# A change to a kernel

A Trainium2 kernel in raw Bass. Each change is traced through the code before it is run; then its result is given, and at the end why.

## The inputs

From the reference program:

~~~python
D_MODEL = 1024
BATCH = 1
SEQ = 256
DEPTH = 1
HEAD_DIM = 64
SWA_HEADS = 8
SWA_KV_HEADS = 2
SWA_WINDOW = 128
SWA_BLOCK = 128
RNN_WIDTH = D_MODEL
RNN_BLOCKS = 16
RNN_BLOCK_WIDTH = RNN_WIDTH // RNN_BLOCKS
RNN_CONV = 4
RGLRU_C = 8.0
MOBA_HEADS = 8
MOBA_BLOCK = 256
MOBA_TOPK = 3
NUM_BUCKETS = 32
MAX_DISTANCE = 2048
D_FF = 2816
FFN_CONV = 3
RMS_EPS = 1e-6
NEG_INF = -1e30
N_BRANCH = 3
SWA_Q = SWA_HEADS * HEAD_DIM
SWA_KV = SWA_KV_HEADS * HEAD_DIM
MOBA_W = MOBA_HEADS * HEAD_DIM
IN_WIDTHS = (SWA_Q, SWA_KV, SWA_KV, RNN_WIDTH, RNN_WIDTH, MOBA_W, MOBA_W, MOBA_W, N_BRANCH * D_MODEL)
IN_OFFSETS = tuple(sum(IN_WIDTHS[:i + 1]) for i in range(len(IN_WIDTHS) - 1))
D_IN = sum(IN_WIDTHS)
D_MIX = SWA_Q + RNN_WIDTH + MOBA_W
DEPTH_2 = 2
MEM_LEN = 256
CONV_D = D_MODEL
CONV_K = 31
N_HEADS = 8
V_DIM = 2 * HEAD_DIM
QK_D = N_HEADS * 2 * HEAD_DIM
ATTN_D = N_HEADS * V_DIM
Q_BLOCK = 128
N_BUCKETS = 32
MAX_DISTANCE_2 = 128
POOL_WINDOWS = (2, 4, 8, 16)
X_HEADS = 4
def setup_inputs(seed=0):
    out = dict(first_inputs(seed))
    for name, value in second_inputs(seed + 1).items():
        if name != "x":
            out[name + "_2"] = value
    return out
def setup_inputs(seed=0):
    import zlib
    import numpy as np
    out = dict(_drawn_inputs(seed))
    spreads = {}
    factors = {'norm_mix': 5.022,
     'norm_ffn': 2.702,
     'qnorm_a': 8.0,
     'knorm_a': 8.0,
     'sinks': 8.0,
     'rnn_conv_b': 7.56,
     'rnn_gate_a_b': 8.0,
     'rnn_gate_x_b': 8.0,
     'qnorm_c': 8.0,
     'knorm_c': 8.0,
     'ffn_conv_b': 6.599,
     'conv_dw_b_2': 2.894,
     'conv_ln_b_2': 6.385,
     'attn_lam_2': 5.036}
    for name, (base, spread) in spreads.items():
        noise = np.random.default_rng([zlib.crc32(name.encode()), seed]).standard_normal(out[name].shape)
        drawn = base * np.exp(spread * noise) if base else spread * noise
        out[name] = __import__('jax').numpy.asarray(drawn.astype(out[name].dtype))
    for name, factor in factors.items():
        out[name] = (out[name] * factor).astype(out[name].dtype)
    return out
~~~

## The kernel

This version passes the check below. Parts that the changes do not touch are left out, as marked.

~~~python
import math
from contextlib import ExitStack
import concourse.bass as bass
from concourse import mybir
F32 = mybir.dt.float32
F32R = mybir.dt.float32r
ALU = mybir.AluOpType
ACT = mybir.ActivationFunctionType
AX_X = mybir.AxisListType.X
P = 128
T = 256
TT = T // P
# ... lines 13 to 33 left out
W_IN_1 = dict(qa=(0, 512), ka=(512, 128), va=(640, 128), xr=(768, 1024), yr=(1792, 1024), qc=(2816, 512),
              kc=(3328, 512), vc=(3840, 512), g=(4352, 3072))
W_IN_2 = dict(a=0, gt=1024, q=2048, k=3072, v=4096, pool=5120, gates=6144)
COL = {}
ROW_TILES = []
def _layout():
    def tile(parts):
# ... lines 41 to 43 left out
        for name, n in parts:
# ... lines 45 to 61 left out
def plan(stop=None):
    S = []
# ... lines 64 to 70 left out
    def add(kind, **k):
        S.append((kind, k))
    def gemm(w, col, kts, x, evac, ft0=0, form="F", cols=COLS, side=(), src=None, **k):
        p = dict(k, id=len(pairs), x=x, last_unit=len(units) + -(-kts // UNIT_KT) - 1, cols=cols)
        pairs.append(p)
        n = -(-kts // UNIT_KT)
        for j in range(n):
            nk = min(UNIT_KT, kts - j * UNIT_KT)
            u = dict(k, n=len(units), w=w, col=col, kt0=j * UNIT_KT, nkt=nk, x=x, ft0=ft0, form=form, cols=cols,
# ... lines 80 to 134 left out
    def x_stats(key):
        flush_residual()
        s = new_stat()
        for p in range(4):
            add("square", key=key, src="x", p=p, v=xv[0])
        add("stat", key=key, s=s)
        add("rstd", key=key, s=s, out="RX")
    def enter(key, name, at_):
        res = pending.pop() if pending else None
        for p in range(4):
# ... lines 145 to 148 left out
            add("square", key=key, src="x", p=p, v=xv[0])
        s = new_stat()
        held.extend([("stat", dict(key=key, s=s)), ("rstd", dict(key=key, s=s, out="RX"))])
    def attention(cfg, n):
        slots, subln = [], []
        if cfg in ("swa", "moba"):
            for i in range(n + 1):
                here, before = dict(cfg=cfg, i=i), dict(cfg=cfg, i=i - 1)
                slots += [([("scores", here)] if i < n else []) + ([("turn", dict(before, m=0))] if i else []),
                          ([("softmax", here)] if i < n else []) + ([("turn", dict(before, m=1))] if i else []),
                          [("pv", before)] if i else []]
            return slots
        for i in range(n + 1):
            here, before = dict(cfg=cfg, i=i), dict(cfg=cfg, i=i - 1)
            if i < n:
                slots.append([("scores", here)])
            if i:
                slots += [[("turn", dict(before, m=m))] for m in range(2 if cfg in ("swa", "moba") else 1)]
                slots[-1] += subln
            slots.append(([("softmax", here)] if i < n else []) + ([("pv", before)] if i else []))
            if i and cfg[:4] == "diff":
                subln = [("subln", dict(before, s=new_stat()))] if i % 2 == 0 else []
# ... lines 171 to 174 left out
    def residual(key, form, **k):
        xv[0] += 1
        pending.append(dict(key=key, form=form, v=xv[0], **k))
    add("setup")
    def mod_tensor(n, s):
        u = dict(n=len(units), w="w_mod", col=n * P, at=n, s=s, by="tensor", src="mod")
        units.append(u)
        return "mod", u
    def mod_vector(n, s, at_):
        steps_ = []
        for half in range(2):
            u = dict(n=len(units), w="w_mod", col=n * COLS, kt0=UNIT_KT * half, nkt=UNIT_KT, cols=COLS, half=half,
# ... lines 187 to 189 left out
        steps_.append(("mod_col", dict(turn=turns[0], at=at_, s=s)))
# ... lines 191 to 200 left out
    first_mods += on_pe + behind + [("mod_sum", dict(first=0, count=2 * NF, s=initial))]
    S += first_mods[:8]
    add("params", part=0)
    add("turn_x")
    S += first_mods[8:16]
    add("bias")
# ... lines 207 to 210 left out
    add("adapt", key="b1h", rstd="b1x", shift=0, scale=1, norm="norm_mix", after=None, v=0)
# ... lines 212 to 214 left out
    def qk_units(name, n, dst, gain):
        for j in range(n):
# ... lines 217 to 219 left out
            k = dict(dst=dst, ft=2 * j, b=b, before=normed[-3] if len(normed) > 2 else None)
            if name == "qa" and j == 1:
                add("params", part=1)
# ... lines 223 to 226 left out
            waiting.append(dict(dst=dst, ft=2 * j, gain=gain, s=s, b=b))
            if len(waiting) > 1:
                add("qk_norm", **waiting.pop(0))
    def rnn_slots():
        slots = []
        for f in range(NF + 3):
            if f < NF:
                slots.append([("rnn_conv", dict(f=f))])
            here = []
            if 2 <= f < NF + 2:
                here.append(("rnn_in", dict(f=f - 2)))
            if 1 <= f <= NF:
                here.append(("rnn_gate", dict(f=f - 1, s=new_stat())))
            if f >= 3:
                slots.append([("rnn_mult", dict(f=f - 3))])
            if here:
                slots.append(here)
        return slots + [[("rnn_sqrt", {})]] + [[("rnn_scan", dict(p=p))] for p in range(4)]
# ... lines 245 to 256 left out
            if j:
                add("gelu", ft=2 * j - 2)
        add("gelu", ft=6)
    def inputs_swa():
        qk_units("qa", 2, "qa", 0)
        qk_units("ka", 1, "ka", 1)
        gemm("w_in", W_IN_1["va"][0], NF, ("H", "b1h"), "evac_v1", form="T", cols=128, dst="va", c0=0)
        add("qk_norm", **waiting.pop(0))
    def inputs_moba():
        qk_units("qc", 2, "qc", 2)
        qk_units("kc", 2, "kc", 3)
        for j in range(2):
            z1("vc", j, "evac_v1", form="T", dst="vc", c0=j * COLS)
        add("qk_norm", **waiting.pop(0))
    def merge_ab():
        branch(0, "oa")
    def merge_b():
        split("G", "ob", "XC", half=True)
        branch(1, "ob")
    def mod_slots(chunks):
        slots, behind = [], []
        for n in chunks:
            s = new_stat()
            first, second, sums = mod_vector(n, s, 0)
            slots += [[first], [second] + behind]
            behind = [sums, ("mod_sum", dict(first=2 * n, count=2, s=s))]
        return slots + [behind]
    add("hankel", which=0, l=0, after=None)
    xy, swa_in, moba_in = collect(inputs_xy), collect(inputs_swa), collect(inputs_moba)
    moba_in = spread(moba_in, attention("swa", 4))
    moba_in.append(("hankel", dict(which=1, l=0, after=("scores", "swa", 3))))
    xr_units = 1 + max(i for i, (kind, _) in enumerate(xy) if kind == "evac_xr")
    S += xy[:xr_units]
    def oa_part():
        split("G", "oa", "qa", fts=4)
        merge_ab()
    oa = collect(oa_part)
    moba = attention("moba", 4)
    first = len(moba) * 3 // 7
    rest = xy[xr_units:] + swa_in + moba_in + spread(oa, moba[:first])
    rest = spread(rest, rnn_slots())
    rest += spread(collect(merge_b), moba[first:])
    def merge_c():
        split("G", "oc", "qc", fts=4, ft0=4)
        branch(2, "oc")
    rest += collect(merge_c)
    begin = [i for i, (kind, _) in enumerate(rest) if kind == "unit"][20]
    S += rest[:begin] + spread(rest[begin:], mod_slots(range(NF, 20)))
    split("H", "b1m", "MG", mg=("b1", 2), half=True)
    for c in range(4):
        gemm("w_out", c * COLS, NF, ("H", "b1m"), "evac_y", ft=2 * c, sq=None, yk="b1r")
    residual("b1r", "gate_mod", chunk=2)
    flush_residual()
    x_stats("b1f")
    add("adapt", key="b1g", rstd="b1f", shift=3, scale=4, norm="norm_ffn", after=readers["H"], v=xv[0])
    add("pads_f1")
    for j in range(11):
        gemm("w_up", j * COLS, NF, ("H", "b1g"), "evac_up1", j=j, val=0)
        gemm("w_up", DFF + j * COLS, NF, ("H", "b1g"), "evac_up1", j=j, val=1)
        if j:
            add("hid_split", gen="b1u", j=j - 1)
    add("hid_split", gen="b1u", j=10)
    def down():
        for c in range(4):
            gemm("w_down", c * COLS, 22, ("HID", "b1u"), "evac_y", ft=2 * c, sq=None, yk="b1s")
    S += spread(collect(down), mod_slots(range(20, 24)))
    residual("b1s", "gate_mod", chunk=5)
    if stop == "block1":
        flush_residual()
        add("finish")
        return order()
    def ffn(l, i):
        key = f"l{l}f{i}"
        enter(key, f"norm{l}", (0, 6)[i] * 8)
        for j in range(11):
            gemm("w1", j * COLS, NF, ("H", key), "evac_ffn_gate", l=l, i=i, j=j)
            gemm("w3", j * COLS, NF, ("H", key), "evac_ffn_val", l=l, i=i, j=j)
            if j:
                add("hid_split", gen=key, j=j - 1)
        add("hid_split", gen=key, j=10)
        s = new_stat()
        for c in range(4):
            gemm("w2", c * COLS, 22, ("HID", key), "evac_y", ft=2 * c, sq=s, yk=key, l=l, i=i,
                 gain=(f"norm{l}", (1, 7)[i] * 8))
            if c:
                add("ystat", s=s, c=c - 1)
        add("ystat", s=s, c=3)
        add("rstd", key=key + "y", s=s, out="RY")
        residual(key, "normed", half=True)
    def z2(l, name, j, evac, form="F", **k):
        gemm("w_in_2", W_IN_2[name] + j * COLS, NF, ("H", f"l{l}m"), evac, form=form, l=l, **k)
    def mixer(l):
        key = f"l{l}m"
        enter(key, f"norm{l}", 16)
        add("pads2", l=l, hid_unit=readers["HID"])
        def glu(js):
            for j in js:
                z2(l, "gt", j, "evac_gate", scaled=True, ft=2 * j)
                z2(l, "a", j, "evac_glu", ft=2 * j)
        def keys_values():
            add("rstd_cols", key=key, s=new_stat())
            for j in range(4):
                z2(l, "k", j, "evac_scaled", dst="k", ft=2 * j, by=1.0)
            add("hankel", which=2, l=l, after=("unit", readers["HID"]))
            for j in range(4):
                z2(l, "v", j, "evac_v2", form="T", dst="v", c0=j * COLS)
            z2(l, "q", 0, "evac_scaled", dst="q", ft=0, by=HD ** -0.5)
        def queries_pool():
            for name, j in (("pool", 3), ("pool", 2), ("q", 1), ("pool", 1), ("pool", 0), ("q", 2), ("q", 3)):
                if name == "q":
                    z2(l, "q", j, "evac_scaled", dst="q", ft=2 * j, by=HD ** -0.5)
                else:
                    z2(l, "pool", j, "evac_pool", ft=2 * j)
                    add("window", g=j, l=l)
            for g in (3, 2, 1, 0):
                for f in (2 * g, 2 * g + 1):
                    add("split", buf="G", gen=key + "p", src="pooled", f=f, ft0=0, after=readers.get("G"), v=0)
            for g in (3, 2, 1, 0):
                gemm("pool_w", 0, 2, ("G", key + "p"), "evac_pool_w", ft0=2 * g, l=l, g=g)
            merge(0, 8, "pool_o", "q", True)
        def merge(b, gate, w, gen, first):
            for c in range(4):
                z2(l, "gates", gate + c, "evac_gate", scaled=True, ft=2 * c)
                gemm(w, c * COLS, NF, ("G", key + gen), "evac_branch", l=l, ft=2 * c, first_branch=first, mg=(key, b))
        def merge_attention():
            split("G", key + "a", "q")
            merge(1, 4, "attn_o", "a", False)
        def conv(features, by):
            return [[("conv31", dict(l=l, f=f, part=part, by=by))] for f in features for part in range(CONV_PARTS)]
        glu((0,))
        by_pool, by_vector = conv(range(1, NF, 2), "pool"), conv(range(0, NF, 2), "vector")
        early = len(by_pool) * 20 // 40
        main = spread(collect(lambda: (glu((1, 2, 3)), keys_values())), by_pool[:early])
        middle = spread(collect(queries_pool), attention(f"diff{l}", 8))
        windows = 1 + max(i for i, (kind, _) in enumerate(middle) if kind == "window")
        last = collect(merge_attention)
        half = 1 + [i for i, (kind, _) in enumerate(last) if kind == "evac_branch"][0]
        main += middle[:windows] + spread(middle[windows:] + last[:half], by_pool[early:])
        S.extend(spread(main, by_vector))
        norm = [[("cln_mean", dict(l=l, s=new_stat()))], [("cln_var", dict(l=l, s=new_stat()))]]
        norm += [[("cln_out", dict(l=l, p=p))] for p in range(4)]
        S.extend(spread(last[half:], norm))
        split("G", key + "c", "TMP", half=True)
        merge(2, 0, "conv_pw", "c", False)
        split("H", key + "o", "MG", mg=(key, 2), half=True)
        s = new_stat()
        mem = f"l{l}cm"
        add("mem_load", l=l, after=("split", "H", key + "o", 7))
        for c in range(4):
            gemm("w_out_2", c * COLS, NF, ("H", key + "o"), "evac_y", ft=2 * c, sq=s, yk=key, l=l, gain=(f"norm{l}", 24))
            if c:
                add("ystat", s=s, c=c - 1)
            if c == 1:
                add("mem_turn", l=l)
            if c == 2:
                split("M", mem, "memf", col=(f"memn{l}", 0))
                for p in range(4):
                    add("square", key=mem, src="memf", p=p, v=0)
        add("ystat", s=s, c=3)
        add("rstd", key=key + "y", s=s, out="RY")
        s = new_stat()
        add("stat", key=mem, s=s)
        add("rstd", key=mem, s=s, out="RM")
        residual(key, "normed", half=False)
    def cross(l):
        key, mem = f"l{l}c", f"l{l}cm"
        enter(key, f"norm{l}", 32)
        for j in range(4):
            gemm("xattn_kv", j * COLS, NF, ("M", mem), "evac_scaled", l=l, dst="xk", ft=2 * j, by=1.0)
        add("rstd_cols", key=mem, s=new_stat())
        def values(j):
            gemm("xattn_kv", D + j * COLS, NF, ("M", mem), "evac_v2", form="T", l=l, dst="xv", c0=j * COLS)
        def queries(j):
            gemm("xattn_q", j * COLS, NF, ("H", key), "evac_scaled", l=l, dst="xq", ft=2 * j, by=(D // 4) ** -0.5)
        queries(0)
        heads = attention(f"cross{l}", 4)
        main = collect(lambda: [(values(i), queries(i + 1)) for i in range(3)])
        S.extend(spread(main, heads[:7]))
        S.extend(heads[7] + heads[8] + heads[9] + heads[10])
        values(3)
        for steps_ in heads[11:]:
            S.extend(steps_)
        split("H", key + "o", "xq")
        s = new_stat()
        for c in range(4):
            gemm("xattn_o", c * COLS, NF, ("H", key + "o"), "evac_y", ft=2 * c, sq=s, yk=key, l=l, gain=(f"norm{l}", 40))
            if c:
                add("ystat", s=s, c=c - 1)
        add("ystat", s=s, c=3)
        add("rstd", key=key + "y", s=s, out="RY")
        residual(key, "normed", half=False)
    for l in range(LAYERS):
# ... lines 449 to 463 left out
def build(nc, a, out, scratch, marks, final, stop=None):
# ... lines 465 to 476 left out
    HALFB = sb("half_gate_bias", [P, 2 * NF])
# ... lines 478 to 525 left out
    names = [f"raw_landed{i}" for i in range(RAW)] + [
# ... lines 527 to 529 left out
        "vec_split", "act_conv", "vec_conv", "pool_conv", "pool_window", "act_products", "hidden_rest", "vec_mod", "c_in", "rows_in2", "act_gelu", "vec_gelu", "pe_mod", "act_setup", "vec_setup",
        "pe_setup", "pool_setup"]
    sems = {n: ctx.enter_context(nc.semaphore(n)) for n in names}
    count = {}
    def up(name, reached=None, by=1):
        count[name] = count.get(name, 0) + by
        if reached is not None:
            marks[reached] = (name, count[name])
        return count[name]
# ... lines 539 to 564 left out
    def att(cfg, i):
        if cfg in ("swa", "moba"):
# ... lines 567 to 569 left out
            return dict(maps=2, q=[q[64 * m:64 * m + 64, i, :] for m in (0, 1)],
# ... lines 571 to 575 left out
        if cfg[:4] == "diff":
            q, k, v = o_m["q"], o_m["k"], o_m["v"]
            return dict(maps=2, q=[q[64 * m:64 * m + 64, i, :] for m in (0, 1)],
# ... lines 579 to 582 left out
        return dict(maps=1, q=[[q[:, 2 * i + f, :] for f in (0, 1)]], k=[[k[:, 2 * i + f, :] for f in (0, 1)]],
# ... lines 584 to 613 left out
    def _(sp):
# ... lines 615 to 673 left out
        sp.wait_ge(sems["act_setup"], at("otok"))
# ... lines 675 to 677 left out
    def _(pe):
        state = dict(att=None, scores=None)
# ... lines 680 to 709 left out
        def pe_params(k):
# ... lines 711 to 713 left out
            else:
                pe.wait_ge(sems["rows_in2"], at("rows2"))
                pe.wait_ge(sems["act_setup"], at("lines_read"))
# ... lines 717 to 750 left out
        def pe_bias(k):
            pe.wait_ge(sems["bias_in"], at("bias_in"))
            pe.wait_ge(sems["vec_setup"], at("relb"))
            pe.wait_ge(sems["act_setup"], at("cols", 0))
# ... lines 755 to 776 left out
        def pe_rstd_cols(k):
            stat_free(k["s"])
            src = o_c["rm"] if k["key"].endswith("cm") else RX
            pe.wait_ge(sems["act_norm"], at("rstd", k["key"]))
# ... lines 781 to 791 left out
        def pe_scores(k):
# ... lines 793 to 795 left out
            else:
                pe.wait_ge(sems["act_setup"], at("lines_read"))
# ... lines 798 to 874 left out
        def pe_cln_mean(k):
            stat_free(k["s"])
            pe.wait_ge(sems["vec_conv"], at("conv", k["l"]))
# ... lines 878 to 884 left out
            pe.wait_ge(sems["act_conv"], at("cln_sq", k["l"]))
# ... lines 886 to 914 left out
        parts = dict(unit=pe_unit, params=pe_params, turn_x=pe_turn_x, mod=pe_mod, mod_col=pe_mod_col, bias=pe_bias, stat=pe_stat, ystat=pe_ystat,
# ... lines 916 to 918 left out
        for kind, k in steps:
            if kind in parts:
                parts[kind](k)
    @block.scalar
    def _(act):
        state = dict(rq=None)
        products = [0]
        def hi(m):
            if m >= len(splits):
                return
            u = splits[m]
            act.wait_ge(*done(("landed", u["raw"])))
            if m >= SPLIT:
                act.wait_ge(sems["gemm_done"], at("unit", splits[m - SPLIT]["n"]))
            s = (slice(None), m % SPLIT, slice(0, u["nkt"]), slice(0, u["cols"]))
            act.copy(WH[s], RAWB[:, u["raw"] % RAW, 0:u["nkt"], 0:u["cols"]]).then_inc(sems["weights_rounded"], 1)
            act.wait_ge(sems["weights_rounded"], up("weights_rounded", ("rounded", m)))
        def rstd(dst, src, scale, eps, sem, name, s):
            act.activation(dst, src, ACT.Ln, bias=EPS[:, eps:eps + 1], scale=scale).then_inc(sems[sem], 1)
            act.wait_ge(sems[sem], up(sem, ("stat_read", s)))
            act.activation(dst, dst, ACT.Exp, scale=-0.5).then_inc(sems[sem], 1)
            act.wait_ge(sems[sem], up(sem, name))
        def act_setup(k):
            act.wait_ge(sems["c_in"], at("c_in"))
            act.activation(o_set["sgc"][:], o_set["c_cols"][:], ACT.Tanh, scale=0.5).then_inc(sems["act_setup"], 1)
            act.wait_ge(sems["act_setup"], up("act_setup", ("c_tanh",)))
        def act_params(k):
            act.wait_ge(sems["pe_setup"], at("rows_T", k["part"]))
            for i in ((0,) if k["part"] == 0 else range(1, len(ROW_TILES))):
                n, at_ = ROW_TILES[i][0], sum(m for m, _ in ROW_TILES[:i])
                act.copy(CT[:, at_:at_ + n], PBF[:, i * P:i * P + n]).then_inc(sems["act_setup"], 1)
                act.wait_ge(sems["act_setup"], up("act_setup", ("cols", k["part"])))
            if k["part"] == 0:
                act.activation(o_set["spt"][:, 0, :], col("lambda", 0, 8), ACT.Abs).then_inc(sems["act_setup"], 1)
                act.wait_ge(sems["act_setup"], up("act_setup"))
                act.activation(o_set["spt"][:, 0, :], o_set["spt"][:, 0, :], ACT.Exp, scale=-1.0).then_inc(sems["act_setup"], 1)
                act.wait_ge(sems["act_setup"], up("act_setup", ("sp_exp",)))
                act.mul(HALFB[:, 0:8], col("gate_a_b", 0, 8), 0.5).then_inc(sems["act_setup"], 1)
                act.wait_ge(sems["act_setup"], up("act_setup"))
                act.mul(HALFB[:, 8:16], col("gate_x_b", 0, 8), 0.5).then_inc(sems["act_setup"], 1)
                act.wait_ge(sems["act_setup"], up("act_setup", ("half_bias",)))
                act.wait_ge(sems["vec_setup"], at("lam_sum"))
                act.activation(o_set["lams"][:], o_set["lams"][:], ACT.Exp).then_inc(sems["act_setup"], 1)
                act.wait_ge(sems["act_setup"], up("act_setup", ("lam_exp",)))
        def act_bias(k):
            act.wait_ge(sems["pe_setup"], at("lines_ps"))
            for i in range(3):
                act.copy(o_set["lines"][:, i, :], PB[0:8, i, 0:LINE]).then_inc(sems["act_setup"], 1)
                act.wait_ge(sems["act_setup"], up("act_setup", ("lines_read",)))
        def act_square(k):
            p = k["p"]
            of_x = k["src"] == "x"
            squares = SQ if of_x else o_c["msq"]
            act.wait_ge(*done(("x", k["v"], p) if of_x else ("memf", k["key"][:2], p // 2)))
            act.activation(squares[:, 2 * p:2 * p + 2, :], BUF[k["src"]][:, 2 * p:2 * p + 2, :],
                           ACT.Square).then_inc(sems["act_norm"], 1)
            act.wait_ge(sems["act_norm"], up("act_norm", ("sq", k["key"], p)))
        def act_rstd(k):
            act.wait_ge(sems["pe_norm"], at("stat", k["s"]))
            rstd({"RX": RX, "RY": RY, "RM": o_c["rm"]}[k["out"]][:], STAT[:, 0:T], 1.0 / D, 0, "act_norm",
                 ("rstd", k["key"]), k["s"])
        def act_adapt(k):
            for f in range(NF):
                act.wait_ge(sems["vec_norm"], at("adapted", k["key"], f))
                if k["after"] is not None:
                    act.wait_ge(sems["gemm_done"], at("unit", k["after"]))
                act.activation(HH[:, f, :], Y[:, f, :], ACT.Identity, bias=MODC[:, 8 * k["shift"] + f:8 * k["shift"] + f + 1]).then_inc(sems["act_split"], 1)
                act.wait_ge(sems["act_split"], up("act_split", ("split_hi", "H", k["key"], f)))
        def act_split(k):
            h = xbuf(k["buf"], k["gen"])[0]
            f = k["f"]
            act.wait_ge(*done(ready_of(k)))
            if k["after"] is not None:
                act.wait_ge(sems["gemm_done"], at("unit", k["after"]))
            src = source(k)
            c = k.get("col")
            scale = 0.5 if k.get("half") else 1.0
            act.activation(h[:, k["ft0"] + f, :], src, ACT.Copy, scale=col(c[0], c[1] + f) if c else scale).then_inc(sems["act_split"], 1)
            act.wait_ge(sems["act_split"], up("act_split", ("split_hi", k["buf"], k["gen"], k["ft0"] + f)))
        def act_evac_y(k):
            act.wait_ge(sems["gemm_done"], at("unit", k["last_unit"]))
            ft = k["ft"]
            if k["sq"] is None:
                act.copy(Y[:, ft:ft + 2, :], slot(k["id"])).then_inc(sems["act_drain"], 1)
                act.wait_ge(sems["act_drain"], up("act_drain", ("evac", k["id"])))
                mark(("y", k["yk"], ft // 2), "act_drain")
                return
            act.activation(SQ[:, ft:ft + 2, :], slot(k["id"]), ACT.Square).then_inc(sems["act_drain"], 1)
            act.wait_ge(sems["act_drain"], up("act_drain", ("sqy", k["sq"], ft // 2)))
            for i in range(2):
                act.activation(Y[:, ft + i, :], slot(k["id"])[:, i, :], ACT.Copy,
                               scale=col(k["gain"][0], k["gain"][1] + ft + i)).then_inc(sems["act_drain"], 1)
                act.wait_ge(sems["act_drain"], up("act_drain", ("evac", k["id"])))
            mark(("y", k["yk"], ft // 2), "act_drain")
        def act_evac_qk(k):
            act.wait_ge(sems["gemm_done"], at("unit", k["last_unit"]))
# ... lines 1015 to 1020 left out
        def act_qk_norm(k):
# ... lines 1022 to 1024 left out
            rstd(RQ[:].rearrange("p a t -> p (a t)"), STAT[:, :], 1.0 / HD, 0, "act_norm", ("rstd_q", k["s"]), k["s"])
# ... lines 1026 to 1031 left out
        def act_softmax(k):
            c = att(k["cfg"], k["i"])
            act.wait_ge(sems["vec_attn"], at("max", k["cfg"], k["i"]))
            for qt in range(2):
                nk = P * (qt + 1) if c["causal"] else T
                for m in range(c["maps"]):
                    j = 2 * qt + m
                    act.activation(c["E"][:, qt, m, 0:nk], scores_at(c, qt, m, nk), ACT.Exp, bias=NM[:, j:j + 1], accum_out=DEN[:, j:j + 1]).then_inc(sems["act_attn"], 1)
# ... lines 1040 to 1054 left out
        def act_subln(k):
# ... lines 1056 to 1058 left out
            rstd(RQ[:].rearrange("p a t -> p (a t)"), STAT[:, :], 1.0 / (2 * HD), 0, "act_attn", ("rstd_q", k["s"]), k["s"])
# ... lines 1060 to 1078 left out
        def act_rnn_gate(k):
            f = k["f"]
            act.wait_ge(sems["pe_rnn"], at("gates", f))
            act.wait_ge(sems["act_setup"], at("half_bias"))
            if f >= 2:
                act.wait_ge(sems["vec_rnn"], at("m2", f - 2))
            for g in range(2):
                act.activation(o_b1["rg"][:, f % 2, g, :], STAT[:, g * T:(g + 1) * T], ACT.Tanh, scale=0.5,
                               bias=HALFB[:, 8 * g + f:8 * g + f + 1]).then_inc(sems["act_rnn"], 1)
# ... lines 1088 to 1125 left out
        def act_up1(k):
# ... lines 1127 to 1133 left out
            act.copy(o_f1["up"][:, v, :, FFN_K - 1:], slot(k["id"])).then_inc(sems["act_drain"], 1)
# ... lines 1135 to 1137 left out
            for i in range(2):
                f = 22 * v + 2 * j + i
                act.activation(o_f1["uc"][:, j % 2, v, i, :], slot(k["id"])[:, i, :], ACT.Identity,
                               scale=col("ffn_conv_w", 44 * (FFN_K - 1) + f),
                               bias=col("ffn_conv_b", f)).then_inc(sems["act_drain"], 1)
# ... lines 1143 to 1145 left out
            src = o_f1["hf1"] if k["gen"] == "b1u" else o_f2["hf"]
            act.wait_ge(sems["vec_ffn"], at("hidden", k["gen"], k["j"]))
            act.copy(h[:, 2 * k["j"]:2 * k["j"] + 2, :], src[:, k["j"] % 2]).then_inc(sems["act_ffn"], 1)
            act.wait_ge(sems["act_ffn"], up("act_ffn", ("hid_hi", k["gen"], k["j"])))
        def act_conv31(k):
            f = k["f"]
            act.wait_ge(sems["vec_conv"], at("glu", k["l"], f // 2 * 2))
            if k["part"] == 0:
                act.activation(Y[:, f, :], o_m["zp"][:, f, 0:T], ACT.Identity, scale=col(f"dw{k['l']}", f), bias=col(f"dw_b{k['l']}", f)).then_inc(sems["act_conv"], 1)
                act.wait_ge(sems["act_conv"], up("act_conv", ("conv0", k["l"], f)))
            if k["by"] == "pool":
                b = products[0] % 2
                if products[0] >= 2:
                    act.wait_ge(sems["pool_conv"], at("products_used", products[0] - 2))
                for i in range(CONV_TAPS):
                    j = 1 + k["part"] * CONV_TAPS + i
                    act.activation(o_m["prod"][:, b, i, :], o_m["zp"][:, f, j:j + T], ACT.Copy,
                                   scale=col(f"dw{k['l']}", 8 * j + f)).then_inc(sems["act_products"], 1)
                    up("act_products", ("products", products[0]))
                products[0] += 1
        def act_cln_mean(k):
            act.wait_ge(sems["pe_norm"], at("stat", k["s"]))
            act.activation(RY[:], STAT[:, 0:T], ACT.Copy, scale=1.0 / D).then_inc(sems["act_conv"], 1)
            act.wait_ge(sems["act_conv"], up("act_conv", ("stat_read", k["s"])))
            mark(("mu", k["l"]), "act_conv")
            act.wait_ge(sems["vec_conv"], at("centred", k["l"]))
            act.activation(SQ[:], Y[:], ACT.Square).then_inc(sems["act_conv"], 1)
            act.wait_ge(sems["act_conv"], up("act_conv", ("cln_sq", k["l"])))
        def act_cln_var(k):
            act.wait_ge(sems["pe_norm"], at("stat", k["s"]))
            rstd(RY[:], STAT[:, 0:T], 1.0 / D, 1, "act_conv", ("cln_rstd", k["l"]), k["s"])
        def act_cln_out(k):
            l, p = k["l"], k["p"]
            s = slice(2 * p, 2 * p + 2)
            act.wait_ge(sems["vec_conv"], at("cln_v", l, p))
            act.activation(Y[:, s, :], o_m["tmp2"][:, s, :], ACT.Tanh, scale=0.5).then_inc(sems["act_conv"], 1)
            act.wait_ge(sems["act_conv"], up("act_conv", ("cln_tanh", l, p)))
        def act_evac_pool_w(k):
            l, g = k["l"], k["g"]
            act.wait_ge(sems["gemm_done"], at("unit", k["last_unit"]))
            for i in range(2):
                f = 2 * g + i
                act.activation(o_m["gh2"][:, f, :], slot(k["id"])[:, i, :], ACT.Copy, scale=col(f"pscale{l}", f)).then_inc(sems["act_split"], 1)
                act.wait_ge(sems["act_split"], up("act_split", ("split_hi", "G", f"l{l}mq", f)))
        def act_finish(k):
            act.wait_ge(sems["pe_setup"], at("out_ps"))
            act.copy(o_o["otok"][:].rearrange("p t d -> p (t d)"), GPF).then_inc(sems["act_setup"], 1)
            act.wait_ge(sems["act_setup"], up("act_setup", ("otok",)))
        parts = dict(setup=act_setup, params=act_params, bias=act_bias, square=act_square, rstd=act_rstd, adapt=act_adapt,
                     split=act_split, evac_y=act_evac_y, evac_qk=act_evac_qk, qk_norm=act_qk_norm,
                     evac_v1=act_evac_v1, softmax=act_softmax, turn=act_turn, pv=act_pv, subln=act_subln,
                     evac_xr=act_evac_xr, evac_yr=act_evac_yr, gelu=act_gelu, rnn_gate=act_rnn_gate, rnn_in=act_rnn_in,
                     rnn_sqrt=act_rnn_sqrt, evac_gate=act_evac_gate, evac_branch=act_gate_tanh, evac_glu=act_gate_tanh, evac_ffn_val=act_ffn_val, evac_up1=act_up1,
                     hid_split=act_hid_split, conv31=act_conv31, cln_mean=act_cln_mean, cln_var=act_cln_var,
                     cln_out=act_cln_out, evac_pool_w=act_evac_pool_w, finish=act_finish)
        for kind, k in steps:
            if kind == "presplit":
                hi(k["m"])
            if kind == "unit":
                hi(k["m"] + AHEAD)
            if kind in parts:
                parts[kind](k)
    @block.vector
    def _(dve):
        def lo(m):
            if m >= len(splits):
                return
            u = splits[m]
            dve.wait_ge(sems["weights_rounded"], at("rounded", m))
            s = (slice(None), m % SPLIT, slice(0, u["nkt"]), slice(0, u["cols"]))
            dve.tensor_tensor(WL[s], RAWB[:, u["raw"] % RAW, 0:u["nkt"], 0:u["cols"]], WH[s], ALU.subtract).then_inc(sems["weights_rest"], 1)
            dve.wait_ge(sems["weights_rest"], up("weights_rest", ("rest", m)))
            mark(("free", u["raw"]), "weights_rest")
        def vec_setup(k):
            V = "vec_setup"
            dve.wait_ge(sems["act_setup"], at("c_tanh"))
            sg = o_set["sgc"][:]
            dve.scalar_tensor_tensor(out=sg, in0=sg, scalar=1.0, in1=o_set["c_cols"][:], op0=ALU.add, op1=ALU.mult).then_inc(sems["vec_setup"], 1)
            dve.wait_ge(sems["vec_setup"], up("vec_setup"))
            dve.tensor_scalar(CC[:], sg, 0.5, None, ALU.mult).then_inc(sems["vec_setup"], 1)
            dve.wait_ge(sems["vec_setup"], up("vec_setup", ("cc",)))
            dve.memset(ONES[:], 1.0).then_inc(sems["vec_setup"], 1)
            dve.wait_ge(sems["vec_setup"], up("vec_setup", ("ones",)))
            dve.memset(EPS[:, 0:1], RMS_EPS).then_inc(sems["vec_setup"], 1)
            dve.wait_ge(sems["vec_setup"], up("vec_setup"))
            dve.memset(EPS[:, 1:2], LN_EPS).then_inc(sems["vec_setup"], 1)
            dve.wait_ge(sems["vec_setup"], up("vec_setup", ("eps",)))
            dve.memset(o_set["relb"][32:33, :], 1.0).then_inc(sems["vec_setup"], 1)
            dve.wait_ge(sems["vec_setup"], up("vec_setup", ("relb",)))
            dve.wait_ge(sems["small_in"], at("small"))
            dve.tensor_scalar(SINK[:], o_set["sinks_in"][:], -1.0, None, ALU.mult).then_inc(sems["vec_setup"], 1)
            dve.wait_ge(sems["vec_setup"], up("vec_setup"))
            lam = o_set["lamb"][:].rearrange("p (a two d) -> p a two d", two=2, d=HD)
            dve.tensor_tensor(o_set["lamp"][:], lam[:, :, 0, :], lam[:, :, 1, :], ALU.mult).then_inc(sems["vec_setup"], 1)
            dve.wait_ge(sems["vec_setup"], up("vec_setup"))
            dve.tensor_reduce(o_set["lams"][:], o_set["lamp"][:], AX_X, ALU.add).then_inc(sems["vec_setup"], 1)
            dve.wait_ge(sems["vec_setup"], up("vec_setup", ("lam_sum",)))
        def vec_turn_x(k):
# ... lines 1244 to 1248 left out
            dve.wait_ge(sems["act_setup"], at("sp_exp"))
# ... lines 1250 to 1273 left out
            dve.wait_ge(sems["act_setup"], at("lam_exp"))
# ... lines 1275 to 1280 left out
        def vec_params(k):
# ... lines 1282 to 1284 left out
            dve.wait_ge(sems["act_setup"], at("cols", 1))
# ... lines 1286 to 1308 left out
        def vec_mod_sum(k):
            s = slice(k["first"], k["first"] + k["count"])
            dve.wait_ge(sems["pe_mod"], at("mod_cols", k["s"]))
            dve.wait_ge(sems["act_setup"], at("cols", 0))
            dve.tensor_tensor(MODC[:, s], STAT[:, 0:k["count"]], col("b_mod", k["first"], k["count"]), ALU.add).then_inc(sems["vec_mod"], 1)
            dve.wait_ge(sems["vec_mod"], up("vec_mod", ("stat_read", k["s"])))
        def vec_adapt(k):
# ... lines 1316 to 1321 left out
            dve.wait_ge(sems["act_norm"], at("rstd", k["rstd"]))
# ... lines 1323 to 1344 left out
        def vec_residual(k):
# ... lines 1346 to 1355 left out
            dve.wait_ge(sems["act_norm"], at("rstd", k["key"] + "y"))
# ... lines 1357 to 1375 left out
        def vec_scaled(k):
            dve.wait_ge(sems["gemm_done"], at("unit", k["last_unit"]))
            dve.wait_ge(sems["act_norm"], at("rstd", k["x"][1]))
# ... lines 1379 to 1456 left out
            dve.memset(o_f1["up"][:, :, :, 0:FFN_K - 1], 0.0).then_inc(sems["vec_ffn"], 1)
# ... lines 1458 to 1514 left out
        def vec_evac_gate(k):
            if k["scaled"]:
                dve.wait_ge(sems["gemm_done"], at("unit", k["last_unit"]))
                dve.wait_ge(sems["act_norm"], at("rstd", k["x"][1]))
# ... lines 1519 to 1534 left out
        def vec_ffn_gate(k):
            b = k["j"] % 2
            dve.wait_ge(sems["gemm_done"], at("unit", k["last_unit"]))
            dve.wait_ge(sems["act_norm"], at("rstd", k["x"][1]))
# ... lines 1539 to 1550 left out
            if k["j"] >= 2:
                dve.wait_ge(sems["hidden_rest"], at("split", "HID", key, 2 * (k["j"] - 2)))
            dve.tensor_tensor(o_f2["hf"][:, b], fa, fb[:], ALU.mult).then_inc(sems["vec_ffn"], 1)
            dve.wait_ge(sems["vec_ffn"], up("vec_ffn", ("hidden", key, k["j"])))
        def vec_up1(k):
            v, j = k["val"], k["j"]
            raw_up, uc = o_f1["up"], o_f1["uc"][:, j % 2]
            dve.wait_ge(sems["act_drain"], at("evac", k["id"]))
            for i in range(2):
                f = 22 * v + 2 * j + i
                for n in range(FFN_K - 1):
                    dve.scalar_tensor_tensor(out=uc[:, v, i, :], in0=raw_up[:, v, i, n:n + T],
                                             scalar=col("ffn_conv_w", 44 * n + f), in1=uc[:, v, i, :], op0=ALU.mult,
                                             op1=ALU.add).then_inc(sems["vec_ffn"], 1)
                    dve.wait_ge(sems["vec_ffn"], up("vec_ffn", ("conv_gate" if v == 0 else "conv_val", j)))
            if v == 1:
                dve.wait_ge(sems["act_ffn"], at("ffn_tanh", "b1u", j))
                dve.scalar_tensor_tensor(out=uc[:, 0], in0=o_f1["fe1"][:], scalar=1.0, in1=uc[:, 0], op0=ALU.add,
                                         op1=ALU.mult).then_inc(sems["vec_ffn"], 1)
                dve.wait_ge(sems["vec_ffn"], up("vec_ffn"))
                if j >= 2:
                    dve.wait_ge(sems["hidden_rest"], at("split", "HID", "b1u", 2 * (j - 2)))
                dve.scalar_tensor_tensor(out=o_f1["hf1"][:, j % 2], in0=uc[:, 0], scalar=0.5, in1=uc[:, 1],
                                         op0=ALU.mult, op1=ALU.mult).then_inc(sems["vec_ffn"], 1)
                dve.wait_ge(sems["vec_ffn"], up("vec_ffn", ("hidden", "b1u", j)))
        def vec_pads2(k):
            V = "vec_conv"
            dve.wait_ge(sems["gemm_done"], at("unit", k["hid_unit"]))
            dve.memset(o_m["zp"][:, :, 0:CONV_K - 1], 0.0).then_inc(sems["vec_conv"], 1)
            dve.wait_ge(sems["vec_conv"], up("vec_conv"))
            dve.memset(o_m["pu"][:, :, 0:POOL_PAD], 0.0).then_inc(sems["vec_conv"], 1)
            dve.wait_ge(sems["vec_conv"], up("vec_conv", ("pads2", k["l"])))
        def vec_glu(k):
            gt, bt = o_m["gt2"][:, ((k["id"] - 1) // 2) % 2], o_m["bt2"]
            dve.wait_ge(sems["gemm_done"], at("unit", k["last_unit"]))
            dve.wait_ge(sems["act_drain"], at("gate_tanh", k["id"] - 1))
            dve.scalar_tensor_tensor(out=bt[:], in0=slot(k["id"]), scalar=0.5, in1=bc(RX[:]), op0=ALU.mult, op1=ALU.mult).then_inc(sems["vec_conv"], 1)
            dve.wait_ge(sems["vec_conv"], up("vec_conv", ("evac", k["id"])))
            dve.scalar_tensor_tensor(out=o_m["zp"][:, k["ft"]:k["ft"] + 2, CONV_K - 1:], in0=gt, scalar=1.0, in1=bt[:], op0=ALU.add, op1=ALU.mult).then_inc(sems["vec_conv"], 1)
            dve.wait_ge(sems["vec_conv"], up("vec_conv", ("glu", k["l"], k["ft"])))
        def vec_conv31(k):
            if k["by"] == "pool":
                return
            l, f = k["l"], k["f"]
            dve.wait_ge(sems["act_conv"], at("conv0", l, f))
            for j in range(1 + k["part"] * CONV_TAPS, 1 + (k["part"] + 1) * CONV_TAPS):
                dve.scalar_tensor_tensor(out=Y[:, f, :], in0=o_m["zp"][:, f, j:j + T], scalar=col(f"dw{l}", 8 * j + f), in1=Y[:, f, :], op0=ALU.mult, op1=ALU.add).then_inc(sems["vec_conv"], 1)
                dve.wait_ge(sems["vec_conv"], up("vec_conv", ("conv", l)))
        def vec_pool_in(k):
            dve.wait_ge(sems["gemm_done"], at("unit", k["last_unit"]))
            dve.tensor_tensor(o_m["pu"][:, k["ft"]:k["ft"] + 2, POOL_PAD:], slot(k["id"]), bc(RX[:]), ALU.mult).then_inc(sems["vec_conv"], 1)
            dve.wait_ge(sems["vec_conv"], up("vec_conv", ("evac", k["id"])))
            mark(("pool_in", k["l"], k["ft"] // 2), "vec_conv")
        def vec_pool_w(k):
            l, g = k["l"], k["g"]
            dve.wait_ge(sems["gemm_done"], at("unit", k["last_unit"]))
            for i in range(2):
                f = 2 * g + i
                dve.wait_ge(sems["act_split"], at("split_hi", "G", f"l{l}mq", f))
                dve.scalar_tensor_tensor(out=o_m["gl2"][:, f, :], in0=slot(k["id"])[:, i, :], scalar=col(f"pscale{l}", f), in1=o_m["gh2"][:, f, :], op0=ALU.mult, op1=ALU.subtract).then_inc(sems["vec_split"], 1)
                dve.wait_ge(sems["vec_split"], up("vec_split", ("split", "G", f"l{l}mq", f)))
            mark(("evac", k["id"]), "vec_split")
        def vec_cln_mean(k):
            dve.wait_ge(sems["act_conv"], at("mu", k["l"]))
            dve.wait_ge(sems["vec_conv"], at("conv", k["l"]))
            dve.wait_ge(sems["pool_conv"], at("conv_by_pool", k["l"]))
            dve.tensor_tensor(Y[:], Y[:], bc(RY[:], NF), ALU.subtract).then_inc(sems["vec_conv"], 1)
            dve.wait_ge(sems["vec_conv"], up("vec_conv", ("centred", k["l"])))
        def vec_cln_out(k):
            l, p, t = k["l"], k["p"], o_m["tmp2"]
            s = slice(2 * p, 2 * p + 2)
            dve.wait_ge(sems["act_conv"], at("cln_rstd", l))
            dve.tensor_tensor(Y[:, s, :], Y[:, s, :], bc(RY[:]), ALU.mult).then_inc(sems["vec_conv"], 1)
            dve.wait_ge(sems["vec_conv"], up("vec_conv"))
            for f in (2 * p, 2 * p + 1):
                dve.tensor_scalar(t[:, f, :], Y[:, f, :], col(f"ln_g{l}", f), col(f"ln_b{l}", f), ALU.mult,
                                  ALU.add).then_inc(sems["vec_conv"], 1)
                dve.wait_ge(sems["vec_conv"], up("vec_conv", ("cln_v", l, p)))
            dve.wait_ge(sems["act_conv"], at("cln_tanh", l, p))
            dve.scalar_tensor_tensor(out=t[:, s, :], in0=Y[:, s, :], scalar=1.0, in1=t[:, s, :], op0=ALU.add,
                                     op1=ALU.mult).then_inc(sems["vec_conv"], 1)
            dve.wait_ge(sems["vec_conv"], up("vec_conv", ("cln", f"l{l}", 2 * p)))
            mark(("cln", f"l{l}", 2 * p + 1), "vec_conv")
        def vec_mem_turn(k):
            for half in range(2):
                dve.wait_ge(sems["pe_norm"], at("mem_ps", k["l"], half))
                dve.tensor_copy(o_c["memf"][:, 4 * half:4 * half + 4, :].rearrange("p f t -> p (f t)"), PBF[:, 0:1024]).then_inc(sems["vec_norm"], 1)
                dve.wait_ge(sems["vec_norm"], up("vec_norm", ("memf", f"l{k['l']}", half)))
        parts = dict(setup=vec_setup, params=vec_params, turn_x=vec_turn_x, mod=vec_mod, mod_sum=vec_mod_sum, adapt=vec_adapt, split=vec_split,
                     residual=vec_residual, rstd_cols=vec_rstd_cols, evac_qk=vec_evac_qk, qk_norm=vec_qk_norm,
                     evac_scaled=vec_scaled, evac_v2=vec_v2, softmax=vec_softmax, pv=vec_pv, subln=vec_subln,
                     pads1=vec_pads1, pads_f1=vec_pads_f1, rnn_conv=vec_rnn_conv, rnn_in=vec_rnn_in, rnn_mult=vec_rnn_mult, evac_yr=vec_evac_yr, gelu=vec_gelu, conv31=vec_conv31, rnn_scan=vec_rnn_scan,
                     evac_gate=vec_evac_gate, evac_branch=vec_evac_branch, evac_ffn_gate=vec_ffn_gate,
                     evac_ffn_val=vec_ffn_val, evac_up1=vec_up1, pads2=vec_pads2,
                     evac_glu=vec_glu, evac_pool=vec_pool_in, evac_pool_w=vec_pool_w,
                     cln_mean=vec_cln_mean, cln_out=vec_cln_out, mem_turn=vec_mem_turn)
        for kind, k in steps:
# ... lines 1648 to 1651 left out
            if kind in parts:
                parts[kind](k)
    @block.gpsimd
    def _(pool):
# ... lines 1656 to 1667 left out
        def pool_bias(k):
            pool.wait_ge(sems["act_setup"], at("lines_read"))
# ... lines 1670 to 1677 left out
            src = bass.AP(tensor=scratch.tensor, offset=k["which"] * 8 * LINE, ap=[[1, P], [LINE, 8], [1, T]])
# ... lines 1679 to 1706 left out
            pool.wait_ge(sems["act_conv"], at("conv0", l, f))
# ... lines 1708 to 1713 left out
        def pool_window(k):
            g = k["g"]
            u = o_m["pu"][:, 2 * g:2 * g + 2, :]
            pool.wait_ge(sems["vec_conv"], at("pool_in", k["l"], g))
# ... lines 1718 to 1737 left out
        parts = dict(setup=pool_setup, bias=pool_bias, hankel=pool_hankel, mem_load=pool_mem_load, hid_split=pool_hid_split, conv31=pool_conv31, window=pool_window, pads1=pool_blocks)
        for kind, k in steps:
            if kind in parts:
                parts[kind](k)
# ... lines 1742 to 1779 left out
~~~

## The check

Each version is built for the chip and then run in the instruction-level simulator with its race detector on. The run must end, and the outputs must be finite and agree with the reference within bounds. A version can fail by a data race, a semaphore race, a deadlock, NaN or inf, wrong values, a read of memory that it has not written, or a refusal by the build. The simulator fills memory that was never written with NaN and refuses most reads of bytes that still belong to an earlier tile.

## Change 1, to the kernel above

~~~diff
--- before.py
+++ after.py
@@ -1595,7 +1595,7 @@
             dve.wait_ge(sems["act_conv"], at("conv0", l, f))
             for j in range(1 + k["part"] * CONV_TAPS, 1 + (k["part"] + 1) * CONV_TAPS):
                 dve.scalar_tensor_tensor(out=Y[:, f, :], in0=o_m["zp"][:, f, j:j + T], scalar=col(f"dw{l}", 8 * j + f), in1=Y[:, f, :], op0=ALU.mult, op1=ALU.add).then_inc(sems["vec_conv"], 1)
-                dve.wait_ge(sems["vec_conv"], up("vec_conv", ("conv", l)))
+                up("vec_conv", ("conv", l))
         def vec_pool_in(k):
             dve.wait_ge(sems["gemm_done"], at("unit", k["last_unit"]))
             dve.tensor_tensor(o_m["pu"][:, k["ft"]:k["ft"] + 2, POOL_PAD:], slot(k["id"]), bc(RX[:]), ALU.mult).then_inc(sems["vec_conv"], 1)
~~~

### Trace

1. The diff has one hunk, in `vec_conv31` on the Vector queue. The line `dve.wait_ge(sems["vec_conv"], up("vec_conv", ("conv", l)))` becomes `up("vec_conv", ("conv", l))`. The wait after each tap goes; the count and the mark `("conv", l)` stay. Buffers touched: `Y[:, f, :]` (read and written), `o_m["zp"][:, f, j:j + T]` (read), the column of `dw{l}` (read). Semaphore: `vec_conv`. No shape, tag or bank changes.

2. Counting. Each tap still carries `.then_inc(sems["vec_conv"], 1)`, and `up` still adds 1 for each. The host count and the hardware count therefore agree, and the last tap still overwrites `marks[("conv", l)]` with the newest value. No later wait asks for more than arrives, so no wait becomes unreachable and no deadlock follows from the count.

3. Tap loop by hand, f = 0, part 0. `dve.wait_ge(sems["act_conv"], at("conv0", l, f))` orders the first tap after ScalarE's write of `Y[:, 0, :]`. Tap j=1 reads zp columns 1 to 256 and `Y[:, 0, :]`, then writes `Y[:, 0, :]` and adds 1 to `vec_conv`, say to c+1. Tap j=2 has `in1=Y[:, f, :]`, the same 256 columns that j=1 writes. Before the change a wait for c+1 stood between them. After it nothing does: the next instruction on the queue is the next `scalar_tensor_tensor`.

4. Question: does the Vector queue itself order tap j=2's read after tap j=1's write? The queue is strict FIFO and a DRAIN separates starts. The Trainium skill's VectorE page states, however, that the DRAIN does not make a same-engine read-after-write safe: with no semaphore between two consecutive DVE operations, the tail of a tile just written was read stale. Here the whole of `Y[:, f, :]` is read right after it is written, including that tail. The pair is a read-after-write and also a write-after-write on the same bytes, with no wait between. The suspicion stays open as a fault.

5. Middle and last trips. `CONV_K` is 31, so taps 1 to 30 are divided over `CONV_PARTS` parts of `CONV_TAPS`; the values of those two constants are in omitted lines. Any part with two or more taps has the pair of step 4 within it. Part p+1 starts with the `conv0` wait again, which was met long before, so it does not order part p's last tap before part p+1's first either. If a part held one tap, the boundary would still depend on other steps placed between by `spread`, whose waits on `vec_conv` might cover it. `act_conv31` loops `for i in range(CONV_TAPS)` into `prod[:, b, i, :]`, a buffer with an index per tap, which points to several taps per part.

6. Could another wait fall between two taps of one part? The body of the loop holds only the instruction and the `up` call. `lo(m)` and other step functions run between steps, not inside this loop. The inner pairs stay uncovered.

7. Consumers elsewhere. `vec_cln_mean` executes `dve.wait_ge(sems["vec_conv"], at("conv", k["l"]))` before subtracting from `Y[:]`, and `pe_cln_mean` has the same wait. These wait for the full count up to the last tap, so the readers of the finished sum are still held. Other producers on `vec_conv`, such as `vec_glu`, increment from the same engine; their later waits cover counts that include the outstanding taps. As these increments come from one engine with strict FIFO execution, the totals cannot be met in a different order by another engine. No semaphore race is seen there.

8. The reads of zp: `act.wait_ge(sems["vec_conv"], at("glu", k["l"], f // 2 * 2))` precedes `conv0`, so zp is written before the taps start, and that chain is intact. The weight columns come from `CT`, written at setup. Nothing unwritten is read, operands are unchanged, and space does not change.

9. Could the result be wrong rather than raced? A stale `in1` would drop taps from the sum, a finite error. But the race detector inspects the accesses themselves, and the unordered pair exists on every schedule, at the first two taps of feature 0 of layer 0. NaN is not implied, since `Y` already holds the ScalarE value.

10. Weighing: counts, later readers and zp are closed. The one open fault is the consecutive accumulations into `Y[:, f, :]` without any wait, which is certain wherever a part has two taps. The forecast is a failure by data race, met at tap 2 of the first Vector convolution part; wrong values would come second.

Verdict before the run: it fails with a data race (chance of passing: 4 in 100).

### Result

The version failed with a data race.

~~~text
RaceCondition: Single-core race (core 0)
READ(y) without proper synchronization with prior op WRITE(y) which is DVE instruction #962, but this READ is only synchronized with DVE instructions through #961.
Prior Instruction I-31990 : DVE TensorScalarPtr wait:S[act_conv]>=1 out=[dt.float32@y_set:[[2048, 128], [1, 256]]] in=[dt.float32@zp_set+1:[[2288, 128], [1, 256]], dt.float32@param_cols_set+421:[[1014, 128], [1, 1]], dt.float32@y_set:[[2048, 128], [1, 256]]] op0=AluOpType.mult reverse0=False op1=AluOpType.add reverse1=False apply_transpose=False is_tensor_scalar_addr=False is_scalar_tensor_tensor=True is_tensor_tensor_scan=False negate_second_output=False  update:S[vec_conv]++1
Current Instruction I-31991 : DVE TensorScalarPtr out=[dt.float32@y_set:[[2048, 128], [1, 256]]] in=[dt.float32@zp_set+2:[[2288, 128], [1, 256]], dt.float32@param_cols_set+429:[[1014, 128], [1, 1]], dt.float32@y_set:[[2048, 128], [1, 256]]] op0=AluOpType.mult reverse0=False op1=AluOpType.add reverse1=False apply_transpose=False is_tensor_scalar_addr=False is_scalar_tensor_tensor=True is_tensor_tensor_scan=False negate_second_output=False  update:S[vec_conv]++1
~~~

## Why change 1 failed

Another version passed the same check. Against the failing version (the hunks that bear on the fault; 6 others are left out):

~~~diff
--- before.py
+++ after.py
@@ -1595,7 +1601,7 @@
             dve.wait_ge(sems["act_conv"], at("conv0", l, f))
             for j in range(1 + k["part"] * CONV_TAPS, 1 + (k["part"] + 1) * CONV_TAPS):
                 dve.scalar_tensor_tensor(out=Y[:, f, :], in0=o_m["zp"][:, f, j:j + T], scalar=col(f"dw{l}", 8 * j + f), in1=Y[:, f, :], op0=ALU.mult, op1=ALU.add).then_inc(sems["vec_conv"], 1)
-                up("vec_conv", ("conv", l))
+                dve.wait_ge(sems["vec_conv"], up("vec_conv", ("conv", l)))
         def vec_pool_in(k):
             dve.wait_ge(sems["gemm_done"], at("unit", k["last_unit"]))
             dve.tensor_tensor(o_m["pu"][:, k["ft"]:k["ft"] + 2, POOL_PAD:], slot(k["id"]), bc(RX[:]), ALU.mult).then_inc(sems["vec_conv"], 1)
~~~

The dependent pair is two consecutive taps in `vec_conv31`. Each `dve.scalar_tensor_tensor(out=Y[:, f, :], ... in1=Y[:, f, :], ...)` reads the 256 columns that the previous tap writes. The changed line `up("vec_conv", ("conv", l))` only advances the host count; it puts no wait on the Vector queue.

The message names the pair. I-31990 reads `zp_set+1` and the weight at 421, so it is tap j=1 of f=0, carrying the wait on `act_conv`. I-31991 reads `zp_set+2` and the weight at 429, 8 columns on as `8 * j + f` gives, so it is j=2, and it carries no wait. The write is DVE instruction #962, while the read is synchronized only through #961.

The printed hunk restores `dve.wait_ge(sems["vec_conv"], up("vec_conv", ("conv", l)))`, which makes each tap wait for its predecessor's completion. That is a cure, not a silencing; the six other hunks are not printed, and the note above the diff says that they do not bear on the fault.

The deciding rule comes from the Trainium skill's VectorE page: the DRAIN does not make a same-engine read-after-write safe, and with no semaphore between consecutive operations the tail of a tile just written was measured stale on trn2. That measurement had a reader that copied the tail alone; here the next tap reads the 256 columns from the first on, so it is not shown that a chip would read stale values and lose taps (this kernel not run on a chip).

The trace in hindsight. Step 4 decided it: it found the unordered read-after-write on `Y[:, f, :]` and rejected the FIFO and DRAIN as protection. The message confirms step 3's taps j=1 and j=2 of f=0.

Step 5 rested on left-out `CONV_PARTS` and `CONV_TAPS`. The message settles its doubt: I-31991 directly follows I-31990 and has no `act_conv` wait, so a part holds at least two taps.

Step 9's wrong finite values were not run, since the race stopped the version first. Step 7's closing of the later readers agrees with the unchanged waits in `vec_cln_mean` and `pe_cln_mean`. The trace named no second fault.

To carry over. When a wait is dropped from a loop on the Vector engine while its count is kept, check whether the next instruction reads what the last one wrote; consecutive in-place accumulations need a wait or an explicit drain between them, since neither queue order nor the automatic DRAIN orders them.
